# A change to a kernel

A Trainium2 kernel in raw Bass. Each change is traced through the code before it is run; then its result is given, and at the end why.

## The inputs

From the reference program:

~~~python
D_MODEL = 1024
BATCH = 1
SEQ = 512
DEPTH = 2
DEC_BATCH = 8
DEC_SEQ = 8
PAST_LEN = 1024
PAGE_SIZE = 128
N_A_LAYERS = (DEPTH + 1) // 2
N_C_LAYERS = DEPTH // 2
MIX_WIDTH = D_MODEL
S5_WIDTH = MIX_WIDTH // 2
S5_GROUP = 16
S5_GROUPS = S5_WIDTH // S5_GROUP
S5_STATE = 64
S5_DT_MIN = 0.001
S5_DT_MAX = 0.1
MOBA_HEADS = 8
MOBA_HEAD_DIM = (MIX_WIDTH - S5_WIDTH) // MOBA_HEADS
MOBA_BLOCK = 256
MOBA_TOPK = 3
MOBA_QCHUNK = 16
ROPE_THETA = 500000.0
ROPE_DIM = MOBA_HEAD_DIM // 4
HGRN_WIDTH = MIX_WIDTH // 2
HGRN_HEADS = 4
HGRN_HEAD_DIM = HGRN_WIDTH // HGRN_HEADS
HGRN_CHUNK = 64
SB_HEADS = 8
SB_HEAD_DIM = (MIX_WIDTH - HGRN_WIDTH) // SB_HEADS
SB_QBLOCK = 128
IN_A = S5_WIDTH + 3 * MOBA_HEADS * MOBA_HEAD_DIM
IN_C = 4 * HGRN_WIDTH + 3 * SB_HEADS * SB_HEAD_DIM
D_FF = 2816
CONV_W = 3
PLE_DIM = 256
POOL_NUM = 5
POOL_DEN = 4
EPS = 1e-6
NEG = -1e30
kernel_name = 'hybrid_s5_moba_hgrn2_stickbreak_step'
~~~

The reference program's inputs, by name, type and shape:

~~~text
x_prompt: float32 [1, 512, 1024]
x_sample: float32 [8, 8, 1024]
p_prompt: float32 [2, 1, 512, 256]
p_sample: float32 [2, 8, 8, 256]
cache_moba_k: float32 [1, 80, 128, 8, 64]
cache_moba_v: float32 [1, 80, 128, 8, 64]
state_s5_re: float32 [1, 8, 32, 64]
state_s5_im: float32 [1, 8, 32, 64]
state_hgrn: float32 [1, 8, 4, 128, 128]
cache_sb_k: float32 [1, 80, 128, 8, 64]
cache_sb_v: float32 [1, 80, 128, 8, 64]
state_ffn: float32 [2, 8, 2, 5632]
page_table: int32 [8, 8]
g_mix_pre: float32 [2, 1024]
g_mix_post: float32 [2, 1024]
g_ffn_pre: float32 [2, 1024]
g_ffn_post: float32 [2, 1024]
w_ffn_up: float32 [2, 1024, 5632]
w_ffn_conv: float32 [2, 3, 5632]
b_ffn_conv: float32 [2, 5632]
w_ffn_down: float32 [2, 2816, 1024]
w_ple_proj: float32 [2, 256, 1024]
w_ple_gate: float32 [2, 1024, 1024]
g_ple: float32 [2, 1024]
w_in_a: float32 [1, 1024, 2048]
w_out_a: float32 [1, 1024, 1024]
s5_a_re: float32 [1, 32, 64]
s5_a_im: float32 [1, 32, 64]
s5_log_dt: float32 [1, 32]
s5_b_re: float32 [1, 32, 64, 16]
s5_b_im: float32 [1, 32, 64, 16]
s5_c_re: float32 [1, 32, 16, 64]
s5_c_im: float32 [1, 32, 16, 64]
s5_d: float32 [1, 32, 16]
s5_w_glu: float32 [1, 512, 512]
s5_b_glu: float32 [1, 512]
w_in_c: float32 [1, 1024, 3584]
w_out_c: float32 [1, 1024, 1024]
hgrn_lb: float32 [2, 512]
g_hgrn_norm: float32 [1, 128]
~~~

## The kernel

This version passes the check below. Parts that the changes do not touch are left out, as marked.

~~~python
from contextlib import ExitStack
import concourse.bass as bass
import numpy as np
from concourse import mybir
F32 = mybir.dt.float32
F32R = mybir.dt.float32r
I32 = mybir.dt.int32
ALU = mybir.AluOpType
ACT = mybir.ActivationFunctionType
AXX = mybir.AxisListType.X
P = 128
D = 1024
KD = D // P
TP = 512
NB = 8
# ... lines 16 to 62 left out
def build(nc, A):
    with ExitStack() as ctx:
# ... lines 65 to 103 left out
        gate_pairs = [split[0], split[2], split[3]] + extra(9216) + [split[1]]
# ... lines 105 to 278 left out
        def act_split_rhs(e, src, high, after=None):
# ... lines 280 to 440 left out
        def act_split_half(e, src, high, half, after=None, ks=range(KD)):
# ... lines 442 to 1032 left out
        NPAIR = NB // 2
        KEYS = PAST + NS
        _c[0] = tmp_at
        qz_at = take(4 * NPAIR * 2 * 32)
        qz_flat = cut(qz_at, 4 * NPAIR * 2 * 32)
        qz = qz_flat.rearrange("p (c i s x) -> p c i s x", c=4, i=NPAIR, s=2)
# ... lines 1039 to 1045 left out
        def between(pieces, u, last, due):
            apart, units = due
            for x in range(u, 8 * NPAIR + 16) if u == last else [u]:
# ... lines 1049 to 1057 left out
        def sp_stream(eng, keys, values, layer, gates):
# ... lines 1059 to 1066 left out
                                gates[at + s]()
                            if layer == 0 and at + s == 2:
                                dst = h_values
                        if n is not None:
                            eng.wait_ge(used, n + s)
                        for g in range(NPG):
                            src = cache[bass.ds(ids[s][g], 1)]
                            src = src.rearrange("a p n -> p (a n)") if len(cache.shape) == 3 else \
                                src.rearrange("a p c n -> p (a c n)")
                            eng.dma_start(dst[:, g, :], src).then_inc(kv_in[at + s], 16)
            pair_of(0, NB * layer - 1 if layer else None)
            with eng.Fori(1, NPAIR) as i:
                pair_of(i, NB * layer - 1 + 2 * i)
        def pe_sample_pair(e, layer, i):
            pe = e.eng
            n = NPAIR * layer + i
            if i == 0:
                pe.wait_ge(queries, layer + 1)
            for s in range(2):
                pe.wait_ge(kv_in[s], 16 * NPG * (n + 1))
                keys = kv[s].rearrange("p g (c n) -> p g c n", c=4)
                for half in range(2):
                    for c in range(4):
                        last = pe.matmul(psum[32 * c:32 * c + 32, 5 + half, :], qz[:, c, i, s, :],
                                         keys[:, 4 * half:4 * half + 4, c, :], start=(s == 0), stop=(s == 1))
                if s == 1:
                    if n >= 1:
                        pe.wait_ge(y_copied, n)
                    for z in range(2):
                        for c in range(4):
                            last = pe.matmul(s_new[32 * c:32 * c + 32], qz[:, c, i, z, :], zqk[:, 4 + c, TP:T],
                                             start=(z == 0), stop=(z == 1))
                last.then_inc(k_used, 1)
                yield
            pe.wait_ge(sw_ready, n + 1)
            for g in range(NPG):
                pe.transpose(psum[:, 5 + g // 4, (g % 4) * P:(g % 4 + 1) * P], wz[:, g * P:(g + 1) * P], ident)
            pe.transpose(s_newt, wz[:, PAST:KEYS], ident).then_inc(wt_full, 1)
            yield
            pe.wait_ge(wt_ready, n + 1)
            for s in range(2):
                pe.wait_ge(kv_in[2 + s], 16 * NPG * (n + 1))
                for g in range(NPG + 1):
                    rows = P if g < NPG else NS
                    held = h_values if layer == 0 and i == 0 and s == 0 else kv[2 + s]
                    v = held[:, g, :] if g < NPG else vs
                    for c in range(4):
                        last = pe.matmul(s_out[32 * c:32 * c + 32, s * P:(s + 1) * P],
                                         wt[0:rows, g, 32 * c:32 * c + 32], v[0:rows, c * P:(c + 1) * P],
                                         start=(g == 0), stop=(g == NPG))
                last.then_inc(v_used, 1)
                yield
            pe.wait_ge(o_scaled, n + 1)
            for s in range(2):
                last = pe.transpose(s_out[:, s * P:(s + 1) * P], osb[:, s * P:(s + 1) * P], ident)
            last.then_inc(ot_full, 1)
            yield
        def act_turned(e, n):
            act = e.eng
            act.wait_ge(wt_full, n + 1)
            if n >= 1:
                act.wait_ge(v_used, 2 * n)
            act.activation(wt[:, 0:NPG, :].rearrange("p (a g) n -> p a (g n)", a=2), psum[:, 5:7, :], ACT.Copy)
            act.activation(wt[0:NS, NPG, :], s_newt, ACT.Copy).then_inc(wt_ready, 1)
        def dve_queries(e):
            v = e.eng
            e.st.do(v.memset(qz_flat, 0.0))
            q = zqk[:, 0:4, TP:T].rearrange("p c (i s t) -> p c i s t", s=2, t=TS)
            for s in range(2):
                for g in range(2):
                    at = 16 * s + 8 * g
                    e.st.do(v.tensor_copy(qz[64 * g:64 * g + 64, :, :, s, at:at + TS], q[64 * g:64 * g + 64, :, :, s, :]))
            v.drain().then_inc(queries, 1)
        def act_out_first(e, layer, scored):
            e.eng.wait_ge(k_used, NB * (layer + 1))
            e.eng.wait_ge(scored, 4 * NH)
            act_slab(e, out_pairs[0], 0)
            act_split_half(e, y, yh, 0, ks=range(4))
        def dve_out_first(e):
            dve_slab(e, out_pairs[0], 0)
# ... lines 1147 to 1153 stand in the diff
                v.wait_ge(ot_full, n)
            if rden is None:
                v.tensor_copy(osb, s_out).then_inc(o_scaled, 1)
            else:
                v.tensor_scalar(osb, s_out, rden, None, ALU.mult).then_inc(o_scaled, 1)
            yield
            v.wait_ge(ot_full, n + 1)
            for s in range(2):
                for g in range(2):
                    at = TP + (2 * i + s) * TS
                    o = s_out[64 * g:64 * g + 64, s * P:(s + 1) * P].rearrange("p (c x) -> p c x", c=4)
                    last = v.tensor_copy(y[64 * g:64 * g + 64, 4:8, at:at + TS], o[:, :, 16 * s + 8 * g:16 * s + 8 * g + TS])
            last.then_inc(y_copied, 1)
            yield
        pb = [cut(unit_at + i * 512, 512) for i in range(2)]
        ptb = [cut(unit_at + (2 + i) * 512, 512).rearrange("p (j n) -> p j n", j=4) for i in range(4)]
        stat = small[:, 8:64]
        sco_ready, nmx_ready, prob_ready, pn_ready, ptr_ready, pt_ready, o_unit, o_copied = (
            sem(x) for x in ("sco_ready", "nmx_ready", "prob_ready", "pn_ready", "ptr_ready", "pt_ready", "o_unit", "o_copied"))
        UNITS = [(2 * c + hh, i) for c in range(4) for i in range(4) for hh in range(2)]
        DUE_A = {"pe": (8, (1, 2, 6, 7, 8, 9)), "act": (8, (5, 5, 6)), "dve": (8, (3, 4, 5, 9, 9))}
        def pe_moba_prompt(e):
            pe = e.eng
            samples = [pe_sample_pair(e, 0, i) for i in range(NPAIR)]
            def scores(u):
                hh, i = UNITS[u]
                r0, c, n = 64 * (hh % 2), hh // 2, P * (i + 1)
                if u >= 2:
                    pe.wait_ge(prob_ready, u - 1)
                pe.matmul(psum[:, u % 2, 0:n], zqk[r0:r0 + 64, c, i * P:(i + 1) * P], zqk[r0:r0 + 64, 4 + c, 0:n],
                          start=True, stop=True).then_inc(sco_ready, 1)
            def outputs(u):
                c, i = UNITS[u][0] // 2, UNITS[u][1]
                pe.wait_ge(pt_ready, u + 2)
                if i == 0 and c >= 1:
                    pe.wait_ge(o_copied, c)
                for j in range(i + 1):
                    for x in (u, u + 1):
                        hh = UNITS[x][0]
                        r0 = 64 * (hh % 2)
                        last = pe.matmul(psum[r0:r0 + 64, 4, i * P:(i + 1) * P],
                                         vt[:, j, hh * HD:(hh + 1) * HD], ptb[x % 4][:, j, :],
                                         start=(j == 0), stop=(j == i))
                        if j == i:
                            last.then_inc(o_unit, 1)
            scores(0)
            for u in range(len(UNITS) + 2):
                if u + 1 < len(UNITS):
                    scores(u + 1)
                if 1 <= u <= len(UNITS):
                    hh, i = UNITS[u - 1]
                    pe.wait_ge(pn_ready, u)
                    if u >= 3:
                        pe.wait_ge(pt_ready, u - 2)
                    for j in range(i + 1):
                        last = pe.transpose(psum[:, 2 + (u - 1) % 2, j * P:(j + 1) * P],
                                            pb[(u - 1) % 2][:, j * P:(j + 1) * P], ident)
                    last.then_inc(ptr_ready, 1)
                if u >= 3 and u % 2 == 1:
                    outputs(u - 3)
                between(samples, u, len(UNITS) + 1, DUE_A["pe"])
        def act_moba_prompt(e):
            act = e.eng
            def copy_out(c):
                act.wait_ge(o_unit, 8 * (c + 1))
                act.activation(y[:, 4 + c, 0:TP], psum[:, 4, :], ACT.Copy).then_inc(o_copied, 1)
            act.wait_ge(stored, 16 * 5)
            act.preload_act_table_set("natural_log_exp_and_others")
            samples = [act_moba_sample(e, i) for i in range(NPAIR)]
            for u in range(len(UNITS) + 1):
                if u < len(UNITS):
                    hh, i = UNITS[u]
                    n = P * (i + 1)
                    act.wait_ge(nmx_ready, u + 1)
                    if u >= 2:
                        act.wait_ge(ptr_ready, u - 1)
                    act.activation(pb[u % 2][:, 0:n], psum[:, u % 2, 0:n], ACT.Exp, scale=ATT_SCALE,
                                   bias=stat[:, 2 + u % 2:3 + u % 2], accum_out=stat[:, 4 + u % 2:5 + u % 2])\
                       .then_inc(prob_ready, 1)
                if u == len(UNITS):
# ... lines 1234 to 1243 left out
                if u == len(UNITS):
                    act_slab(e, out_pairs[1], 1)
                    copy_out(3)
                between(samples, u, len(UNITS), DUE_A["act"])
        def dve_moba_prompt(e):
# ... lines 1249 to 1251 left out
            samples = [dve_moba_sample(e, i) for i in range(NPAIR)]
# ... lines 1253 to 1628 left out
        def pe_layer_end(e, acc, layer):
# ... lines 1630 to 1644 left out
            pe_sweeps(e, acc, gate_pairs, (hh_, hl_), gate_sums, layer + 1 < DEPTH)
# ... lines 1646 to 1648 left out
            src = psum[:, 2 * t.s:2 * t.s + 2, 0:HALF]
            act_part_square(e, [z.rearrange("p (a n) -> p a n", a=2) for z in out_sums[half]], j, src)
            e.eng.activation(a[:, 2 * j:2 * j + 2, COLS[half]], src, ACT.Copy).then_inc(copied["act"], 1)
            if j == 3:
                e.part_sqs += 4
                e.part_sums += 2
        def act_sweep_gate(e, t, j, half):
            wait_filled(e, t)
            e.eng.activation(a[:, 2 * j:2 * j + 2, COLS[half]], psum[:, 2 * t.s:2 * t.s + 2, 0:HALF], ACT.Sigmoid)\
                .then_inc(copied["act"], 1)
        def act_gate_square(e, j, half):
            e.prods += 1
            e.eng.wait_ge(prod_ready, e.prods)
            act_part_square(e, [z.rearrange("p (a n) -> p a n", a=2) for z in gate_sums[half]], j,
                            a[:, 2 * j:2 * j + 2, COLS[half]])
            if j == 3:
                e.part_sqs += 4
                e.part_sums += 2
        def act_slab(e, pair_, slot, used=None):
            e.raws[slot] += 1
            e.eng.wait_ge(raw_in[slot], 16 * e.raws[slot])
            if used is not None:
                e.eng.wait_ge(acc_ready, used)
            act_high(e, slabs[:, slot], pair_[0], wh_ready)
        def dve_slab(e, pair_, slot):
            e.splits += 1
            e.eng.wait_ge(wh_ready, e.splits)
            dve_low(e, slabs[:, slot], *pair_, wl_ready)
        def act_layer_end(e, acc, layer):
            t = sweep_tiles(acc, True)
            late = acc.next("act")
            n0 = acc.n
            act_split_half(e, y, yh, 0, ks=range(4, KD))
            for n in range(2, 4):
                act_slab(e, out_pairs[n], n)
            act_split_half(e, y, yh, 1)
            for j in range(4):
                act_sweep_out(e, t[f"A{j}"], j, 0)
                if j < 2:
                    act_slab(e, out_pairs[4 + 2 * j], 2 * j)
                    act_slab(e, out_pairs[5 + 2 * j], 2 * j + 1)
            act_sweep_out(e, t["B0"], 0, 1)
            act_rstd(e, t["nA"], COLS[0])
            act_slab(e, split[0], 0)
            act_slab(e, split[1], 1)
            act_squares(e, 0)
            act_sweep_out(e, t["B1"], 1, 1)
            act_slab(e, split[2], 2)
            act_slab(e, split[3], 3)
            act_sweep_out(e, t["B2"], 2, 1)
            act_rstd(e, t["pA"], COLS[0])
            act_split_half(e, y, a, 0, (x_new, 2 * KD * e.pre))
            act_sweep_out(e, t["B3"], 3, 1)
            act_rstd(e, late, COLS[1])
            act_squares(e, 1)
            e.lates += 1
            act_rstd(e, pair(n0 % 4)[:, 1, :], COLS[1], (late_norm, e.lates))
            act_split_half(e, y, a, 1, (x_new, 2 * KD * e.pre + KD))
            e.pre += 1
            act_up(e, acc)
            act_down(e, acc, down_sums)
            t = down_tiles(acc)
            def turned(m):
                wait_filled(e, t[f"p{m}"])
                e.eng.activation(halves(y[:, m, :]), pair(t[f"p{m}"].s), ACT.Copy).then_inc(copied["act"], 1)
            turned(0)
            act_rstd(e, t["n"], slice(0, T))
            act_slab(e, gate_pairs[0], 0)
            for m in range(1, KD):
                turned(m)
                e.eng.wait_ge(h_new, e.adds + m)
                act_high(e, h[:, m - 1, COLS[0]], hh_[:, m - 1, COLS[0]], xh_ready)
            e.eng.wait_ge(h_new, e.adds + KD)
            act_high(e, h[:, KD - 1, COLS[0]], hh_[:, KD - 1, COLS[0]], xh_ready)
            for n in range(1, 4):
                act_slab(e, gate_pairs[n], n)
            e.adds += KD
            e.parts += KD
            for k in range(KD):
                e.eng.wait_ge(h_new, e.adds + k + 1)
# ... lines 1729 to 1743 stand in the diff
                        e.fills[n] += 1
                    for n in (2, 3):
                        act_row_slab(e, 0, n)
            act_sweep_gate(e, t["B0"], 0, 1)
            act_rstd(e, t["nA"], COLS[0])
            act_gate_square(e, 0, 1)
            if pre:
                act_squares(e, 0)
                for n in range(2):
                    act_row_slab(e, 0, n, t["B1"].n)
            act_sweep_gate(e, t["B1"], 1, 1)
            act_gate_square(e, 1, 1)
            act_sweep_gate(e, t["B2"], 2, 1)
            act_gate_square(e, 2, 1)
            if pre:
                act_rstd(e, t["pA"], COLS[0])
                act_split_half(e, y, a, 0, (x_new, 2 * KD * e.pre))
            act_sweep_gate(e, t["B3"], 3, 1)
            act_gate_square(e, 3, 1)
        def dve_layer_end(e, acc, layer):
            v = e.eng
            t = sweep_tiles(acc, True)
            late = acc.next("act")
            dve_split_half(e, y, yh, y, 0, ks=range(4, KD))
            for n in range(1, 4):
                dve_slab(e, out_pairs[n], n)
            dve_split_half(e, y, yh, y, 1)
            for j in range(2):
                if j:
                    dve_part_sum(e, out_sums[0], 1)
                dve_slab(e, out_pairs[4 + 2 * j], 2 * j)
                dve_slab(e, out_pairs[5 + 2 * j], 2 * j + 1)
            dve_part_sum(e, out_sums[0], 2)
            e.part_sqs += 4
            e.part_sums += 2
            arrive = x_in if layer == 0 else None
            dve_update(e, layer, "g_mix_post", 0, arrive)
            dve_slab(e, split[0], 0)
            dve_slab(e, split[1], 1)
            dve_part_sum(e, out_sums[1], 1)
            dve_slab(e, split[2], 2)
            dve_slab(e, split[3], 3)
            dve_part_sum(e, out_sums[1], 2)
            e.part_sqs += 4
            e.part_sums += 2
            dve_pre(e, layer, "g_ffn_pre", 0)
            dve_split_half(e, y, a, y, 0)
            dve_update(e, layer, "g_mix_post", 1, arrive)
            dve_pre(e, layer, "g_ffn_pre", 1)
            dve_split_half(e, y, a, y, 1)
            dve_up(e, acc, layer)
            dve_down(e, acc, down_sums)
            t = down_tiles(acc)
            dve_update(e, layer, "g_ffn_post", 0)
            dve_slab(e, gate_pairs[0], 0)
            dve_split_half(e, h, hh_, hl_, 0)
            for n in range(1, 4):
                dve_slab(e, gate_pairs[n], n)
            dve_update(e, layer, "g_ffn_post", 1, rs=False)
# ... lines 1803 to 1808 stand in the diff
                v.wait_ge(*t["AB"[half] + str(j)].out)
                z = a[:, 2 * j:2 * j + 2, COLS[half]]
                v.tensor_tensor(z, z, y[:, 2 * j:2 * j + 2, COLS[half]], ALU.mult).then_inc(prod_ready, 1)
            for j in range(2):
# ... lines 1813 to 1820 stand in the diff
            e.part_sums += 2
            if pre:
                for n in (2, 3):
                    dve_row_slab(e, 0, n)
            product(3, 0)
            product(0, 1)
            dve_update(e, layer, "g_ple", 0)
            if pre:
                for n in range(2):
                    dve_row_slab(e, 0, n)
            product(1, 1)
            dve_part_sum(e, gate_sums[1], 1)
            product(2, 1)
            dve_part_sum(e, gate_sums[1], 2)
            e.part_sqs += 4
            e.part_sums += 2
            if pre:
                dve_pre(e, layer + 1, "g_mix_pre", 0)
                for k in range(6):
                    dve_row_x(e, k, 0)
            product(3, 1)
            if pre:
                for k in (6, 7):
                    dve_row_x(e, k, 0)
                e.parts += KD
        def sp_layer_end(ld, at, up_stage, pre):
            for _ in range(KD - RAW):
                ld.load_raw()
            at += 11
            sp_up(ld, at)
            at += 2 * FT
            for n in range(6):
                ld.load_down(n)
            for s in (pe_stage, act_stage, dve_stage):
                ld.sp.wait_ge(s, up_stage)
            plew_row = ld.row + KD
            for j in range(2):
                ld.sp.dma_start(plew[:, j], A["w8"][plew_row + j].rearrange("p (k n) -> p k n", k=KD)).then_inc(pw_in, 16)
            for n in range(6, 2 * KD):
                ld.load_down(n)
            ld.until[DRING * 11:] = [(acc_ready, at + KD)] * (RING * KD - DRING * 11)
            at += KD + 9
            sp_split_first(ld)
            for _ in range(KD - RAW):
                ld.load_raw()
            ld.row += 2
            first_b, last_b = at + 5, at + 8 + (2 if pre else 1)
            ld.until[RAW * KD:(RAW + 2) * KD] = [(acc_ready, first_b)] * (2 * KD)
            ld.until[(RAW + 2) * KD:] = [(acc_ready, last_b)] * (2 * KD)
            return last_b
        _c[0] = mixer_free
        def heads(at, n=T):
            return cut(at, HH * n).rearrange("p (h t) -> p h t", h=HH)
        qh, kh, bh, gh = (heads(take(HH * T)) for _ in range(4))
        vh = cut(take(4 * 512), 4 * 512).rearrange("p (i n) -> p i n", i=4)
        vhs = cut(take(512), 512)
        scratch = _c[0]
        ex = heads(take(HH * T))
        ke = heads(take(HH * T))
        att_at = take(HH * NCL * P)
        att = cut(att_at, HH * NCL * P).rearrange("p (u t) -> p u t", t=CL)
        att_s = cut(take(HH * NS), HH * NS).rearrange("p (h t) -> p h t", h=HH)
        kt_at = take(2048)
        qe = heads(kt_at, HALF)
        kt = cut(kt_at, 2048).rearrange("p (u d) -> p u d", d=P)
        assert scratch <= WX and _c[0] <= 27952, _c[0]
        s0 = ring[:, 0:NB * HH * P].rearrange("p (b h v) -> p b h v", b=NB, h=HH)
        decay = rstd[:, HH * P:HH * P + HH * NB].rearrange("p (h b) -> p h b", h=HH)
        sp_state = a_sb[:, NB * HH * P:(NB + 1) * HH * P].rearrange("p (h v) -> p h v", h=HH)
        kt_s = rstd[0:NS, 0:HH * P].rearrange("p (h d) -> p h d", h=HH)
        vx = y_sb[0:NS, 0:HH * NB * P].rearrange("p (h b v) -> p h b v", h=HH, b=NB)
        lbt = [small[:, 16 + 4 * i:20 + 4 * i] for i in range(10)]
        def rows_tiles(acc):
            order = ["n", "r00", "r01", "p", "r10", "r11"] + [f"r{g}{i}" for g in range(2) for i in (2, 3, 4)]
            return {x: acc.next("act") for x in order}
        def pe_rows(e, t, g, i, ks=range(KD), parts=None):
            n = P if i < 4 else NS
            if 0 in ks:
                wait_emptied(e, t)
            for k in ks:
# ... lines 1901 to 2254 left out
                dve_slab_c(e, n)
            for i, w in enumerate(LEVELS):
                for g in range(2):
                    if i:
                        add_level(i - 1, g)
                    else:
                        add_diagonal(g)
                    xx = blocks(ex, i, g)
                    v.wait_ge(exa_ready, 2 * i + g + 1)
                    do(tt(qe[:, GROUPS[g], 0:columns(i) // 2].rearrange("p h (n x) -> p h n x", x=w),
                          blocks(qh, i, g)[:, :, :, w:], xx[:, :, :, w:], ALU.mult))
                    tt(blocks(ke, i, g)[:, :, :, 0:w], blocks(kh, i, g)[:, :, :, 0:w], xx[:, :, :, 0:w], ALU.mult)\
                        .then_inc(qk_ready, 1)
                v.wait_ge(qk_ready, 2 * i + 2)
                if i + 1 < len(LEVELS):
                    differences(i + 1)
                if i < 6:
                    dve_slab_c(e, 14 + i)
            e.mark()
            for g, hs in enumerate(GROUPS):
                add_level(len(LEVELS) - 1, g)
                for z, n, at in ((bh[:, hs, 0:TP], CL, 0), (bh[:, hs, TP:T], TS, TP)):
                    k = (TP if at == 0 else NS) // n
                    zz = z.rearrange("p h (n x) -> p h n x", x=n)
                    last = tt(ke[:, hs, at:at + k * n].rearrange("p h (n x) -> p h n x", x=n),
                              zz[:, :, :, n - 1:n].to_broadcast([P, 2, k, n]), zz, ALU.subtract)
                last.then_inc(ex_ready, 1)
            for g, hs in enumerate(GROUPS):
                v.wait_ge(exa_ready, 2 * len(LEVELS) + g + 1)
                tt(ke[:, hs, :], ke[:, hs, :], kh[:, hs, :], ALU.mult).then_inc(kk_ready, 1)
        def dve_hgrn(e, acc):
            v, do = e.eng, e.st.do
            tt = v.tensor_tensor
            blk = con[0:NS, 4 * P:4 * P + NB]
            def values_of(hh):
                tt(vx[:, hh, :, :], vhs[0:NS, hh * P:(hh + 1) * P].unsqueeze(1).to_broadcast([NS, NB, P]),
                   blk.unsqueeze(2).to_broadcast([NS, NB, P]), ALU.mult).then_inc(vx_ready, 1)
            def sample_update(hh):
                v.wait_ge(sk_mm, hh + 1)
                for b in range(NB):
                    last = v.scalar_tensor_tensor(s0[:, b, hh, :], s0[:, b, hh, :], decay[:, hh, b:b + 1],
                                                  psum[:, sample_banks(hh)[b // 4], (b % 4) * P:(b % 4 + 1) * P],
                                                  ALU.mult, ALU.add)
                last.then_inc(sk_new, 1)
            def prompt_update(c):
                v.wait_ge(st_mm, c + 1)
                if c == 0:
                    v.tensor_copy(sp_state, psum[:, 5, :].rearrange("p (h v) -> p h v", h=HH)).then_inc(st_new, 1)
                else:
                    v.wait_ge(os_ready, c)
                    for hh in range(HH):
                        last = v.scalar_tensor_tensor(sp_state[:, hh, :], sp_state[:, hh, :],
                                                      ex[:, hh, (c + 1) * CL - 1:(c + 1) * CL],
                                                      psum[:, 5 + c % 2, hh * P:(hh + 1) * P], ALU.mult, ALU.add)
                    last.then_inc(st_new, 1)
                v.wait_ge(st_new, c + 1)
            v.wait_ge(acc_ready, acc.n)
            values_of(0)
            values_of(1)
            v.wait_ge(exb_ready, 1)
            do(v.tensor_copy(decay, ex[:, :, TP + TS - 1::TS]))
            tt(qh, qh, ex, ALU.mult).then_inc(qx_ready, 1)
            prompt_update(0)
            v.wait_ge(so_ready, 1)
            sample_update(0)
            values_of(2)
            values_of(3)
            for c in range(1, NCL):
                prompt_update(c)
            v.wait_ge(os_ready, NCL - 1)
            v.tensor_copy(kh[:, GROUPS[1], 0:TP], psum[:, GROUPS[1], :]).then_inc(od_ready, 1)
            for hh in range(1, HH):
                sample_update(hh)
            v.wait_ge(sk_mm, HH)
            g_col = vec[:, NVEC + VEC["g_hgrn"]:NVEC + VEC["g_hgrn"] + 1]
            for g, hs in enumerate(GROUPS):
                v.wait_ge(exa_ready, 2 * len(LEVELS) + 3 + g)
                out = y_sb[:, 2 * g * T:(2 * g + 2) * T].rearrange("p (h t) -> p h t", h=2)
                do(v.scalar_tensor_tensor(out, kh[:, hs, :], g_col, ex[:, hs, :], ALU.mult, ALU.mult))
                do(tt(out, out, gh[:, hs, :], ALU.mult))
# ... lines 2335 to 2341 stand in the diff
        SBU = [(2 * c + hh, j) for c in range(4) for j in (3, 2, 1, 0) for hh in range(2)]
        def pe_sb_prompt(e):
            pe = e.eng
            samples = [pe_sample_pair(e, 1, i) for i in range(NPAIR)]
            def scores(u):
                hh, j = SBU[u]
                r0, c, n = 64 * (hh % 2), hh // 2, TP - P * j
                if u >= 2:
                    pe.wait_ge(zc_ready, u - 1)
                pe.matmul(psum[:, u % 2, 0:n], zqk[r0:r0 + 64, 4 + c, j * P:(j + 1) * P], zqk[r0:r0 + 64, c, j * P:TP],
                          start=True, stop=True).then_inc(zs_ready, 1)
            def sums(u):
                n = TP - P * SBU[u][1]
                b = 2 + u % 2
                pe.wait_ge(sp_ready, u + 1)
                if u >= 2:
                    pe.wait_ge(d_ready, u - 1)
                last = pe.matmul(psum[:, b, 0:P], tri, s_t[u % 4][:, 0:P], start=True, stop=True)
                if n > P:
                    pe.matmul(psum[:, b, P:n], tri, s_t[u % 4][:, P:n], start=True, stop=False)
                    last = pe.matmul(psum[:, b, P:n], ones, r_t[u % 4][:, 0:n - P], start=False, stop=True)
                last.then_inc(tt_ready, 1)
            def outputs(u):
                c, j = SBU[u][0] // 2, SBU[u][1]
                pe.wait_ge(w_ready, u + 2)
                if j == 3 and c >= 1:
                    pe.wait_ge(ocp_ready, c)
                for x in (u, u + 1):
                    hh = SBU[x][0]
                    r0 = 64 * (hh % 2)
                    pe.matmul(psum[r0:r0 + 64, 4, j * P:TP], vt[:, j, hh * HD:(hh + 1) * HD], w_t[x % 4][:, 0:TP - P * j],
                              start=(j == 3), stop=True, skip_group_check=True).then_inc(ow_ready, 1)
            scores(0)
            for u in range(len(SBU) + 4):
                if u + 1 < len(SBU):
                    scores(u + 1)
                if 2 <= u < len(SBU) + 2:
                    sums(u - 2)
                if u >= 5 and u % 2 == 1:
                    outputs(u - 5)
                between(samples, u, len(SBU) + 3, DUE_C["pe"])
        def act_sb_prompt(e):
            act = e.eng
            act.preload_act_table_set("natural_log_exp_and_others")
            def copy_out(c):
                act.wait_ge(ow_ready, 8 * (c + 1))
                act.activation(y[:, 4 + c, 0:TP], psum[:, 4, :], ACT.Copy).then_inc(ocp_ready, 1)
            samples = [act_sb_sample(e, i) for i in range(NPAIR)]
            for u in range(len(SBU) + 3):
                if u < len(SBU):
                    n = TP - P * SBU[u][1]
                    act.wait_ge(zs_ready, u + 1)
                    if u >= 4:
                        act.wait_ge(d_ready, u - 3)
                    act.activation(z_t[u % 4][:, 0:n], psum[:, u % 2, 0:n], ACT.Copy, scale=ATT_SCALE).then_inc(zc_ready, 1)
                if 1 <= u <= len(SBU):
                    n, x = TP - P * SBU[u - 1][1], s_t[(u - 1) % 4]
                    act.wait_ge(nz_ready, u)
                    e.st.do(act.activation(x[:, 0:n], x[:, 0:n], ACT.Exp))
                    act.activation(x[:, 0:n], x[:, 0:n], ACT.Ln, bias=one_col).then_inc(l_ready, 1)
                if u >= 3:
                    n, x = TP - P * SBU[u - 3][1], w_t[(u - 3) % 4]
                    act.wait_ge(d_ready, u - 2)
                    act.activation(x[:, 0:n], x[:, 0:n], ACT.Exp).then_inc(w_ready, 1)
                if u >= 12 and (u - 12) % 8 == 0:
                    copy_out((u - 12) // 8)
                between(samples, u, len(SBU) + 2, DUE_C["act"])
            act_out_first(e, 1, zs_ready)
            act_slab(e, out_pairs[1], 1)
            copy_out(3)
        def dve_sb_prompt(e):
            v, do = e.eng, e.st.do
            tt = v.tensor_tensor
            dve_queries(e)
            samples = [dve_sb_sample(e, i) for i in range(NPAIR)]
            causal = lcon[:, LCON[1]["causal"]:LCON[1]["causal"] + P]
            for u in range(len(SBU) + 3):
                if u >= 3:
                    k = u - 3
                    n = TP - P * SBU[k][1]
                    v.wait_ge(tt_ready, k + 1)
                    if k >= 4:
                        v.wait_ge(ow_ready, k - 3)
                    tt(w_t[k % 4][:, 0:n], z_t[k % 4][:, 0:n], psum[:, 2 + k % 2, 0:n], ALU.subtract).then_inc(d_ready, 1)
                if 1 <= u <= len(SBU):
                    k = u - 1
                    n, x = TP - P * SBU[k][1], s_t[k % 4]
                    v.wait_ge(l_ready, k + 1)
                    v.scalar_tensor_tensor(x[:, 0:n], z_t[k % 4][:, 0:n], 0.0, x[:, 0:n], ALU.max, ALU.add)\
                     .then_inc(sp_ready, 1)
                if u < len(SBU):
                    n, z = TP - P * SBU[u][1], z_t[u % 4]
                    v.wait_ge(zc_ready, u + 1)
                    do(tt(z[:, 0:P], z[:, 0:P], causal, ALU.add))
                    if u >= 4:
                        v.wait_ge(tt_ready, u - 3)
                    v.scalar_tensor_tensor(s_t[u % 4][:, 0:n], z[:, 0:n], -1.0, z[:, 0:n], ALU.mult, ALU.min)\
                     .then_inc(nz_ready, 1)
                if 1 <= u <= len(SBU):
                    k = u - 1
                    j, x = SBU[k][1], s_t[k % 4]
                    n = TP - P * j
                    if j:
                        r = r_t[(k + 2) % 4]
                        v.wait_ge(sp_ready, k + 1)
                        if k >= 2:
                            v.wait_ge(tt_ready, k - 1)
                        do(v.tensor_copy(r[:, 0:P], x[:, 0:P]))
# ... lines 2450 to 2455 stand in the diff
            act.activation(z[:, 0:PAST].rearrange("p (a n) -> p a n", a=2), psum[:, 5:7, :], ACT.Copy,
                           scale=ATT_SCALE).then_inc(z_copied, 1)
            yield
            act.wait_ge(neg_ready, i + 1)
            e.st.do(act.activation(x, x, ACT.Exp))
            yield
            act.activation(x, x, ACT.Ln, bias=one_col).then_inc(soft_ready, 1)
            yield
            act.wait_ge(sub_ready, i + 1)
            act.activation(z, z, ACT.Exp).then_inc(sw_ready, 1)
            yield
            act_turned(e, NPAIR + i)
            yield
        def dve_sb_sample(e, i):
            v, do, z, x = e.eng, e.st.do, wz, we
            tt, stt = v.tensor_tensor, v.scalar_tensor_tensor
            v.wait_ge(k_used, NB + 2 * i + 2)
            v.wait_ge(wt_full, NPAIR + i)
            new = lcon[:, LCON[1]["new"] + NS * i:LCON[1]["new"] + NS * (i + 1)]
            do(stt(z[:, PAST:KEYS], s_new, ATT_SCALE, new, ALU.mult, ALU.add))
            v.wait_ge(z_copied, i + 1)
            stt(x, z, -1.0, z, ALU.mult, ALU.min).then_inc(neg_ready, 1)
            yield
            v.wait_ge(soft_ready, i + 1)
            do(stt(x, z, 0.0, x, ALU.max, ALU.add))
            yield
            do(v.tensor_tensor_scan(out=x[:, ::-1], data0=one_col.to_broadcast([P, KEYS]), data1=x[:, ::-1], initial=0.0,
                                    op0=ALU.mult, op1=ALU.add))
            yield
            tt(z, z, x, ALU.subtract).then_inc(sub_ready, 1)
            yield
            yield from dve_outputs(e, i, NPAIR + i, None)
        y_stored = sem("y_stored")
        @block.sync
        def _(sp):
            for k in range(KD):
                sp.dma_start(h[:, k], A["x"].rearrange("(k p) t -> p k t", p=P)[:, k]).then_inc(x_in[k], 16)
            sp.dma_start(con[:, :], A["con"]).then_inc(con_in, 16)
            sp.dma_start(small[:, :], A["small"]).then_inc(con_in, 16)
            sp.wait_ge(x_in[5], 16)
            sp.dma_start(vec[:, :], A["vec"]).then_inc(vec_in, 16)
            ld = Loader(sp)
            sp_proj_a(ld, 1)
            at = 1 + 33 + 12 + 8
            ld.load(0, at + 2)
            ld.load(1, at + 4)
            at += 4
            def after_rotation():
                sp.wait_ge(roped, 1)
            def after_states():
                sp.wait_ge(acc_ready, 1 + 12 + 5 + 12 + 16 + 8)
            sp.wait_ge(pages_in, 16)
            sp.wait_ge(acc_ready, 1 + 12 + 5 + 12 + 16)
            sp_stream(sp, A["moba_k"], A["moba_v"], 0, {2: after_rotation, 3: after_states})
            sp_split_first(ld)
            for k in range(KD):
                sp.dma_start(h[:, k], A["x"].rearrange("(k p) t -> p k t", p=P)[:, k]).then_inc(x_in[k], 16)
            at = sp_layer_end(ld, at, 3, True)
            for s in (pe_stage, act_stage, dve_stage):
                sp.wait_ge(s, 2)
            sp.dma_start(lcon[:, :], A["lcon"][1]).then_inc(lcon_in, 16)
            sp_proj_c(ld, at)
            at += 32
            tile_splits.append(ld.splits)
            def after_recurrence():
                for s in (pe_stage, act_stage, dve_stage):
                    sp.wait_ge(s, 5)
            for s in (pe_stage, act_stage, dve_stage):
                sp.wait_ge(s, 4)
            sp_stream(sp, A["sb_k"], A["sb_v"], 1, {2: after_recurrence})
            sp.wait_ge(stored, 16 * 11)
            sp_split_first(ld)
            sp_layer_end(ld, at, 7, False)
            for half in range(2):
                for k in range(KD):
                    sp.wait_ge(h_new, (10 + half) * KD + k + 1)
                    sp.dma_start(A["o_h"].rearrange("(k p) t -> p k t", p=P)[:, k, COLS[half]], h[:, k, COLS[half]])\
                        .then_inc(y_stored, 16)
            sp.wait_ge(y_stored, 16 * 2 * KD)
        @block.gpsimd
# ... lines 2536 to 2793 left out
~~~

## The check

Each version is built for the chip and then run in the instruction-level simulator with its race detector on. The run must end, and the outputs must be finite and agree with the reference within bounds. A version can fail by a data race, a semaphore race, a deadlock, NaN or inf, wrong values, a read of memory that it has not written, or a refusal by the build. The simulator fills memory that was never written with NaN and refuses most reads of bytes that still belong to an earlier tile.

## Change 1, to the kernel above

~~~diff
--- before.py
+++ after.py
@@ -1147,7 +1147,7 @@
             dve_split_half(e, y, yh, y, 0, ks=range(4))
         def dve_outputs(e, i, n, rden):
             v = e.eng
-            if i == NPAIR - 1:
+            if n == NPAIR - 1:
                 dve_out_first(e)
             v.wait_ge(v_used, 2 * n + 2)
             if n >= 1:
@@ -1729,15 +1729,14 @@
                 act_high(e, h[:, k, COLS[1]], hh_[:, k, COLS[1]], xh_ready)
                 if k in (3, 5):
                     act_slab(e, gate_pairs[4 + (k - 3) // 2], (k - 3) // 2)
+            for n in range(2, 4):
+                act_slab(e, gate_pairs[4 + n], n)
             e.parts += KD
             e.adds += KD
             pre = layer + 1 < DEPTH
             t = sweep_tiles(acc, pre)
             for j in range(4):
                 act_sweep_gate(e, t[f"A{j}"], j, 0)
-                if j == 1:
-                    act_slab(e, gate_pairs[6], 2)
-                    act_slab(e, gate_pairs[7], 3)
                 act_gate_square(e, j, 0)
                 if pre and j == 2:
                     for n in range(2):
@@ -1803,6 +1802,8 @@
             for n in range(2):
                 dve_slab(e, gate_pairs[4 + n], n)
             dve_split_half(e, h, hh_, hl_, 1)
+            for n in range(2, 4):
+                dve_slab(e, gate_pairs[4 + n], n)
             pre = layer + 1 < DEPTH
             t = sweep_tiles(acc, pre)
             def product(j, half):
@@ -1813,8 +1814,6 @@
                 product(j, 0)
                 if j:
                     dve_part_sum(e, gate_sums[0], 1)
-                    dve_slab(e, gate_pairs[6], 2)
-                    dve_slab(e, gate_pairs[7], 3)
             product(2, 0)
             dve_part_sum(e, gate_sums[0], 2)
             e.part_sqs += 4
@@ -2335,7 +2334,7 @@
         z_t, s_t, w_t = ([cut(unit_at + (4 * j + i) * 512, 512) for i in range(4)] for j in range(3))
         r_t = [cut(unit_at + 12 * 512 + i * 384, 384) for i in range(4)]
         assert unit_at + 12 * 512 + 4 * 384 <= 27952
-        DUE_C = {"pe": (8, (2, 3, 9, 9, 9, 10)), "act": (8, (4, 5, 6, 8, 9)), "dve": (8, (4, 6, 7, 8, 10, 10))}
+        DUE_C = {"pe": (8, (0, 0, 6, 6, 6, 8)), "act": (8, (1, 2, 3, 5, 6)), "dve": (8, (1, 3, 4, 5, 8, 8))}
         zs_ready, zc_ready, nz_ready, l_ready, sp_ready, tt_ready, d_ready, w_ready, ow_ready, ocp_ready = (
             sem(x) for x in ("zs_ready", "zc_ready", "nz_ready", "l_ready", "sp_ready", "tt_ready", "d_ready", "w_ready",
                              "ow_ready", "ocp_ready"))
@@ -2450,6 +2449,7 @@
                         if j < 3:
                             do(tt(r[:, P:n], x[:, P:n], r_t[k % 4][:, 0:n - P], ALU.add))
                 between(samples, u, len(SBU) + 2, DUE_C["dve"])
+            dve_out_first(e)
         def act_sb_sample(e, i):
             act, z, x = e.eng, wz, we
             act.wait_ge(k_used, NB + 2 * i + 2)
~~~

### Trace

1. The hunks in order.
- `dve_outputs`: the guard goes from `i == NPAIR - 1` to `n == NPAIR - 1`; it governs `dve_out_first` (`out_pairs[0]` low half, `y`, `wl_ready`).
- `act_layer_end`: gate slabs 6 and 7 (raw slots 2 and 3, `wh_ready`) move from after tile A1 to before tile A0.
- `dve_layer_end`: the same two `dve_slab` calls move ahead of the products, after `dve_split_half(e, h, hh_, hl_, 1)`.
- `DUE_C`: layer 1 sample pieces are issued earlier. This touches banks 5 and 6, `s_new`, `s_out`, `wz`, `we`, `wt`, `osb`, and `k_used`, `z_copied`, `wt_full`, `wt_ready`, `o_scaled`, `ot_full`, `y_copied`.
- `dve_sb_prompt`: `dve_out_first(e)` is added after the loop.

2. Is `dve_out_first` run exactly once per layer? Layer 1 calls `dve_outputs(e, i, NPAIR + i, None)`, so n runs 4..7 and the guard never holds; the added call supplies the one. In layer 0 the body of `dve_moba_sample` is left out. `pe_sample_pair` uses `n = NPAIR * layer + i`, so n = i and n = 3 matches i = 3. One `dve_slab` each, so `e.splits` keeps its sequence. ACT's partner for layer 1, `act_out_first(e, 1, zs_ready)`, stands after the ACT loop.

3. Does the moved call block anything? It waits on `wh_ready`, which ACT raises after `k_used` reaches 16 and `zs_ready` reaches 32. PE reaches `scores(31)` at u = 30 and the last key piece at u = 24. None of PE's printed sample or prompt waits needs the low slab. Under the new table the DVE output pieces of sample 3 fall at 24 + 8 = 32, while ACT raises `wh_ready` only after its u = 34; the old place could therefore have stalled, and the move after the loop removes that. No cycle here.

4. Do the piece counts match? PE yields twice for keys, once for transposes, twice for values, once for turned outputs: 6, and the table has (0, 0, 6, 6, 6, 8). ACT yields 5 against (1, 2, 3, 5, 6). DVE yields 4 plus 2 in `dve_outputs` against (1, 3, 4, 5, 8, 8). All counts agree. Part of `between` is left out; piece j of sample i is read as due at 8i + unit.

5. First trip, u = 0. PE now issues both key pieces. They wait `queries` >= 2, raised by `dve_queries` before the DVE loop, and `kv_in[0]`, `kv_in[1]` >= 16 * NPG * 5. The key loads of `sp_stream` layer 1 for its first pair come after the stage 4 waits; the values (from `at + s == 2`) sit behind `after_recurrence`. Their slots need `k_used` 7 and 8, met in layer 0. `y_copied` >= 4 is also a layer 0 count. The waits are met without later PE work.

6. Could PE overwrite banks 5 to 7 while the recurrence still reads them? Formerly the first key matmul also followed `sums(0)`, which waits `sp_ready`. DVE's reads of `psum[:, 5 + c % 2, ...]` and the sample banks precede `dve_queries`, whose increment is on `v.drain()`. On the ACT side, DVE's closing products wait `exa_ready` at `2 * len(LEVELS) + 3 + g`, so ACT's work up to those increments is complete too. ACT's recurrence code is left out; a later ACT read of those banks is not visible, and none is needed by the printed normalisation.

7. Middle trip, sample 1 (n = 5). u = 8: PE issues the key pieces. u = 9: ACT waits `k_used` 8 + 4 = 12 and copies `wz`; DVE waits the same, `wt_full` 5 and `z_copied` 2. u = 10: ACT waits `neg_ready` 2, raised by DVE at 9. u = 11: ACT makes Ln, DVE waits `soft_ready` 2 in its own `between(11)`. ACT needs `d_ready` 9 there, issued at the head of DVE's step 11, so it is not behind the wait. u = 12: scan. u = 13: DVE subtracts, ACT waits `sub_ready` 2. u = 14: PE waits `sw_ready` 6, transposes, ACT's `act_turned` raises `wt_ready` 6, PE goes on to the values. ACT reaches `between(14)` with `d_ready` 12, which needs `tt_ready` 12, from `sums(11)` at PE step 13. All providers are earlier or outside the blocked code.

8. Does PE deadlock at u = 16, where the last piece of sample 1 and both key pieces of sample 2 meet? Piece 6 waits `o_scaled` 6, from DVE's `between(16)`. DVE reaches it with `tt_ready` 14 (`sums(13)`, PE step 15), `ow_ready` 10 (`outputs(10)` at PE step 15 has issued units 10 and 11), and `zc_ready` 17 plus `l_ready` 16 from ACT step 16, which needs `zs_ready` 17, from PE step 15. PE then raises `ot_full` 6, DVE raises `y_copied` 6, and PE's second key piece of sample 2 passes `pe.wait_ge(y_copied, n)` with n = 6.

9. That chain needs sample 1 served before sample 2 at one u. The former table also met there (10 and 2), but its `y_copied` wait fell one u later, so it proves nothing about the order. The deciding lines of `between` are left out. An ascending walk of `samples` is harmless; a descending one would hang. This remains the main unseen point.

10. Are reused buffers protected? Banks 5 and 6 for the next keys: PE has waited `wt_ready`, raised after ACT's copy of both. `s_new` shares its use with `s_out`, guarded by `y_copied`. `wz` is rewritten by ACT after its own `wait_ge(wt_full, n + 1)` and by DVE after `wait_ge(wt_full, NPAIR + i)`. `wt` waits `v_used` 2n, `osb` waits `ot_full` n. All guards are counts.

11. Last trip: sample 3 ends at PE u = 32 and DVE u = 32, below the loop ends 35 and 34. `copy_out` on ACT at u = 12 waits `ow_ready` 8, met by `outputs(6)` at PE step 11. Nothing is left over.

12. Gate slabs: does moving them starve or reorder anything? Old and new order of increments on `wh_ready` and `wl_ready` is pairs 4, 5, 6, 7. Slots 2 and 3 were last used by pairs 2 and 3, whose `dve_slab` calls precede `dve_update(..., 1, rs=False)`. SP issues its four `load_raw` calls consecutively after `sp_split_first`. `load_raw` itself is left out, but no acc-tile wait between them is printed. DVE's slab 6 waits for ACT, which needs `h_new` and raw data, both available without tile A0.

13. Can the earlier writes hit memory still read? Pair 7 is `split[1]`, pair 6 lies in `extra(9216)`. The former place followed A1's fill. Now the protecting events are ACT's `turned(1..7)`, each with `wait_filled`, plus `act_rstd(e, t["n"], ...)`, and all `h_new` waits of the second half. By the Trainium skill's tensor engine page MATMULs complete in program order, so PE's work up to the last of those tiles is complete. What remains on PE is the gate sweep, which reads pairs as operands. The address map is left out, so an overlap with pairs 0..5 cannot be summed, but distinct pairs live together in the passing kernel.

14. Does `e.parts += KD` now falling after the slabs matter? `act_slab` reads only `raws`, `raw_in` and `wh_ready`, with `used` None. It does not.

15. Weighing: the riskiest new access is PE's second key piece writing `s_new` at the same u as the previous sample's output transposes; `pe.wait_ge(y_copied, n)` protects the memory, and the order inside `between` decides progress. The schedule shift and the relocated `dve_out_first` fit each other. The forecast is a pass, with a hang as the remaining risk.

Verdict before the run: it passes the check (chance of passing: 82 in 100).

### Result

The version passed the check.

## Why change 1 passed

A near version deadlocked:

~~~text
DeadlockException: Deadlock detected!
simulate(): machine quiescent with 16 timeline(s) still parked — deadlock:
  Core 0: ACT waits for DVE, DVE waits for ACT.
  The program has branches, so an instruction said to be still to come may never run.
  Core 0: ACT is stuck at I-3555 (Activation, kernel.py:2404): d_ready (Sem226) is 30 and must be >= 31. DVE I-7425 (TensorTensor, kernel.py:2424) would add 1, but
~~~

From that version to this one:

~~~diff
--- before.py
+++ after.py
@@ -1148,5 +1148,5 @@
         def dve_outputs(e, i, n, rden):
             v = e.eng
-            if i == NPAIR - 1:
+            if n == NPAIR - 1:
                 dve_out_first(e)
             v.wait_ge(v_used, 2 * n + 2)
@@ -2450,4 +2450,5 @@
                             do(tt(r[:, P:n], x[:, P:n], r_t[k % 4][:, 0:n - P], ALU.add))
                 between(samples, u, len(SBU) + 2, DUE_C["dve"])
+            dve_out_first(e)
         def act_sb_sample(e, i):
             act, z, x = e.eng, wz, we
~~~

The riskiest place is the first output slab of layer 1. `dve_out_first` makes DVE wait for `wh_ready`, which ACT raises in `act_out_first(e, 1, zs_ready)`, issued after ACT's prompt loop ends at u = 34.

The old `DUE_C` put DVE's output pieces of sample 3 at 24 + 10 = 34, its last trip. By then the head of that trip had issued the last `d_ready` increment. The new table puts them at 24 + 8 = 32.

The near version has this table but keeps `if i == NPAIR - 1:`, so DVE blocks inside trip 32. By then it has added `d_ready` for k = 0 to 29, which is the 30 in the message. ACT's wait for 31 is `act.wait_ge(d_ready, u - 2)` at u = 33. DVE would add it at the head of its own trip 33. ACT needs that trip to reach `act_out_first`, and DVE needs `act_out_first` to leave trip 32.

Here `if n == NPAIR - 1:` is false for layer 1, where n is 4 to 7, and `dve_out_first(e)` stands after the DVE loop. Every `d_ready` increment is then issued before the wait. The rule comes from the code: an in-order engine must not wait for a signal that its peer issues only after that engine's later increments. The message confirms it.

The trace in hindsight. The forecast was right. Step 3 decided it: the sample 3 pieces fall at 32, ACT's signal follows its u = 34, and the slab is placed after the loop.



Steps 4, 8 and 9 read the left-out part of `between` as running pieces at 8i + unit. The near run's stop at 30 agrees with that for sample 3. The pass settles that the order at u = 16 does not hang in the simulator. Step 2 relied on the left-out `dve_moba_sample`, step 6 on left-out ACT recurrence code, and step 13 on a left-out address map; the pass shows no fault in the simulator at any of them. It settles nothing about the chip, which is not run.

To carry over. When a schedule table moves a piece to an earlier trip, look for a wait in that piece whose signal the peer engine issues only after its loop. Then check whether that loop still needs increments from the waiting engine's later trips.
